# A change to a kernel

A Trainium2 kernel in Tile for eight cores. Each change is traced through the code before it is run; then its result is given, and at the end why.

## The inputs

From the reference program:

~~~python
D_MODEL = 2048
BATCH = 1
SEQ = 512
DEPTH = 1
N_META = 16
EPS = 1e-6
MLA_HEADS = 16
Q_LORA = 512
KV_LORA = 512
QK_NOPE = 128
QK_ROPE = 64
V_HEAD = 128
ROPE_THETA = 10000.0
Q_BLOCK = 128
SSM_WIDTH = 1024
SSM_GROUP = 16
SSM_GROUPS = SSM_WIDTH // SSM_GROUP
SSM_STATE = 64
DT_MIN = 1e-3
DT_MAX = 1e-1
N_BRANCH = 2
D_FF = -(-8 * D_MODEL // (3 * 256)) * 256
OFF_Q = Q_LORA
OFF_KV = OFF_Q + KV_LORA
OFF_KR = OFF_KV + QK_ROPE
OFF_U = OFF_KR + SSM_WIDTH
IN_WIDTH = OFF_U + N_BRANCH * D_MODEL
kernel_name = "hybrid_mla_s5_gated_block"
~~~

The reference program's inputs, by name, type and shape, before any split over the cores:

~~~text
x: bfloat16 [1, 512, 2048]
meta_tokens: bfloat16 [16, 2048]
norm_mix: bfloat16 [1, 2048]
w_in: bfloat16 [1, 2048, 6208]
norm_q: bfloat16 [1, 512]
w_q_up: bfloat16 [1, 512, 3072]
norm_kv: bfloat16 [1, 512]
w_kv_up: bfloat16 [1, 512, 4096]
w_attn_proj: bfloat16 [1, 2048, 2048]
ssm_lambda_re: bfloat16 [1, 64, 64]
ssm_lambda_im: bfloat16 [1, 64, 64]
ssm_log_step: bfloat16 [1, 64]
ssm_b_re: bfloat16 [1, 64, 64, 16]
ssm_b_im: bfloat16 [1, 64, 64, 16]
ssm_c_re: bfloat16 [1, 64, 16, 64]
ssm_c_im: bfloat16 [1, 64, 16, 64]
ssm_d: bfloat16 [1, 64, 16]
w_glu_val: bfloat16 [1, 1024, 2048]
w_glu_gate: bfloat16 [1, 1024, 2048]
w_out: bfloat16 [1, 2048, 2048]
norm_ffn: bfloat16 [1, 2048]
w_ffn_gate: bfloat16 [1, 2048, 5632]
w_ffn_up: bfloat16 [1, 2048, 5632]
w_ffn_down: bfloat16 [1, 5632, 2048]
norm_final: bfloat16 [2048]
~~~

## The kernel

This version passes the check below. Parts that the changes do not touch are left out, as marked.

~~~python
import math
import numpy as np
import concourse.bass as bass
from concourse import mybir
AF = mybir.ActivationFunctionType
ALU = mybir.AluOpType
AX = mybir.AxisListType
BF = mybir.dt.bfloat16
HF = mybir.dt.float16
F32 = mybir.dt.float32
ALL = ("core_a", "core_b", "hbm")
GROUPS = [list(range(8))]
D = 2048
T = 528
NT = 512
NM = 16
EPS = 1e-6
OFF_KR = 1024
OFF_U = 1088
OFF_G = 2112
FF = 704
NC = 132
INV2PI = 0.15915494309189535
TWOPI = 6.283185
MAGIC = 12582912.0
NEG = -1.0e30
def input_shard_spec():
    return {
        "w_q_up": (None, None, ALL),
        "w_kv_up": (None, None, ALL),
        "w_attn_proj": (None, None, ALL),
        "ssm_lambda_re": (None, ALL, None),
        "ssm_lambda_im": (None, ALL, None),
        "ssm_log_step": (None, ALL),
        "ssm_b_re": (None, ALL, None, None),
        "ssm_b_im": (None, ALL, None, None),
        "ssm_c_re": (None, ALL, None, None),
        "ssm_c_im": (None, ALL, None, None),
        "ssm_d": (None, ALL, None),
        "w_glu_val": (None, None, ALL),
        "w_glu_gate": (None, None, ALL),
        "w_out": (None, None, ALL),
        "norm_ffn": (None, ALL),
        "w_ffn_gate": (None, None, ALL),
        "w_ffn_up": (None, None, ALL),
        "w_ffn_down": (None, None, ALL),
        "norm_final": (ALL,),
    }
class Arena:
    def __init__(self, pool, limit):
        self.pool, self.limit, self.used = pool, limit, []
    def __call__(self, name, shape, dtype, life):
        size = int(np.prod(shape[1:])) * mybir.dt.size(dtype)
        size = (size + 31) // 32 * 32
        a, b = life
        busy = sorted((o, o + s) for o, s, x, y in self.used if not (y < a or b < x))
        off = 0
        for lo, hi in busy:
            if off + size <= lo:
                break
            off = max(off, hi)
        assert off + size <= self.limit, f"SBUF full at {name}: {off + size}"
        self.used.append((off, size, a, b))
        return self.pool.tile(shape, dtype, name=name, tag=name, offset=off)
def _host_tables():
    half = 32
    freqs = (10000.0 ** (-np.arange(half, dtype=np.float32) / half)).astype(np.float32)
    ang = np.arange(T, dtype=np.float32)[:, None] * freqs[None, :]
    c, s = np.cos(ang).T, np.sin(ang).T
    cos = np.concatenate([c, c, c, c], 0)
    sin = np.concatenate([-s, s, -s, s], 0)
    return np.concatenate([cos, sin], 1).astype(np.float16)
ORDERED = {mybir.EngineType.PE, mybir.EngineType.DVE, mybir.EngineType.Activation, mybir.EngineType.Pool}
def kernel(tc, ins, outs):
    with tc.manual_schedule(engines=ORDERED):
        _body(tc, ins, outs)
def _body(tc, ins, outs):
    nc = tc.nc
    out = outs[0]
    V, S, G, PE = nc.vector, nc.scalar, nc.gpsimd, nc.tensor
    pid = nc.partition_id()
    streams = [0]
    def gather(dst, src, pattern="R p f -> S p R f"):
        streams[0] += 1
        with tc.collective(replica_groups=GROUPS, shared_outs=[dst], sems=1, stream=f"s{streams[0] % 4}") as cc:
            (recv,) = cc.sems
            inc = cc.remote_dma_broadcast_einops(dst, src, remote_sem=recv, repeat=pattern)
            cc.wait_inc(recv, inc, acquire=[dst])
    def after(dma, inst):
        tc.add_manual_dep(dma.ins, inst.ins.name,
                          mybir.DependencyInfo(mybir.DependencyClass.Sync, mybir.DependencyReason.DATA), reason="order of loads")
    with tc.sbuf_pool(name="sb", bufs=1) as pool, tc.psum_pool(name="pp", bufs=1) as pp:
        al = Arena(pool, 207 * 1024)
        def P1(name="ps", dtype=F32, w=512):
            return pp.tile([128, w], dtype, tag="ps", bufs=4, name=name)
        def P2(name="ps2", dtype=F32, w=1024):
            return pp.tile([128, w], dtype, tag="ps2", bufs=2, name=name)
        gm = al("gm", [24, 128], BF, (0, 0))
        ident = al("ident", [128, 128], BF, (0, 99))
        identf = al("identf", [128, 128], F32, (0, 1))
        V.memset(ident[:], 0.0)
        V.memset(identf[:], 0.0)
        xm = al("xm", [NM, D], BF, (0, 0))
        warm = al("warm", [128, 512], BF, (0, 0))
        G.memset(warm[:], 0.0)
        for t in (ident, identf):
            G.affine_select(out=t[:], in_=t[:], compare_op=ALU.not_equal, fill=1.0, base=0,
                            pattern=[[-1, 128]], channel_multiplier=1)
        ones = al("ones", [128, 128], BF, (0, 99))
        V.memset(ones[:], 1.0)
        cst = al("cst", [128, 4], F32, (0, 99))
        for i, v in enumerate([EPS, -0.5 * math.log(192.0), 0.25 * TWOPI]):
            V.memset(cst[:, i:i + 1], v)
        c_eps, c_sc, c_q = cst[:, 0:1], cst[:, 1:2], cst[:, 2:3]
        w_in = ins["w_in"]
        xq = [al(f"xq{q}", [128, 4, 512], BF, (0, 0)) for q in range(4)]
        wqkv = [al(f"wqkv{q}", [128, 4, 128], BF, (0, 0)) for q in range(4)]
        def load_x(q):
            nc.sync.dma_start(out=xq[q][:], in_=ins["x"][0, :, 512 * q:512 * q + 512].rearrange("(i p) c -> p i c", p=128))
        def load_w(q):
            nc.sync.dma_start(out=wqkv[q][:], in_=w_in[0, 512 * q:512 * q + 512, bass.ds(pid * 128, 128)].rearrange("(k p) c -> p k c", p=128))
        for f, q in ((load_x, 0), (load_w, 0), (load_x, 1), (load_w, 1), (load_x, 2), (load_w, 2), (load_x, 3), (load_w, 3)):
            f(q)
        nc.scalar.dma_start(out=gm[0:16, :], in_=ins["norm_mix"][0, :].rearrange("(k p) -> k p", p=128))
        nc.scalar.dma_start(out=gm[16:20, :], in_=ins["norm_q"][0, :].rearrange("(k p) -> k p", p=128))
        nc.scalar.dma_start(out=gm[20:24, :], in_=ins["norm_kv"][0, :].rearrange("(k p) -> k p", p=128))
        nc.scalar.dma_start(out=xm[0:NM, :], in_=ins["meta_tokens"][:, :])
        ms = al("ms", [128, 256], BF, (0, 0))
        nc.scalar.dma_start(out=ms[:], in_=ins["meta_tokens"][:, :].rearrange("t (s c) -> (t s) c", s=8))
        S.preload_act_table_set("natural_log_exp_and_others")
        ropetab = nc.inline_tensor(_host_tables(), name="ropetab")
        L4 = (0, 4)
        lre = al("lre", [128, 4], BF, L4)
        lim = al("lim", [128, 4], BF, L4)
        lst = al("lst", [128, 4], BF, L4)
        nc.sync.dma_start(out=lre[:], in_=ins["ssm_lambda_re"][0].rearrange("(j g) n -> (g n) j", g=2))
        nc.sync.dma_start(out=lim[:], in_=ins["ssm_lambda_im"][0].rearrange("(j g) n -> (g n) j", g=2))
        for g2 in range(2):
            nc.sync.dma_start(out=lst[64 * g2:64 * g2 + 64, :], in_=ins["ssm_log_step"][0].rearrange("(j g) -> g j", g=2)[g2:g2 + 1].to_broadcast([64, 4]))
        wu = al("wu", [128, 16, 128], BF, (0, 2))
        def load_u(z):
            nc.sync.dma_start(out=wu[:, 8 * z:8 * z + 8], in_=w_in[0, 1024 * z:1024 * z + 1024, bass.ds(pid * 128 + OFF_U, 128)].rearrange("(k p) c -> p k c", p=128))
        wkr = al("wkr", [128, 16, 64], BF, (0, 2))
        nc.sync.dma_start(out=wkr[:], in_=w_in[0, :, OFF_KR:OFF_U].rearrange("(k p) c -> p k c", p=128))
        ropek = al("ropek", [128, 2, 66], HF, (0, 3))
        nc.sync.dma_start(out=ropek[:], in_=ropetab[:].rearrange("p (a t) -> p a t", a=2)[:, :, bass.ds(pid * 66, 66)])
        load_u(0)
        load_u(1)
        wg = al("wg", [128, 2, 16, 256], BF, (0, 4))
        def load_g(b, z):
            return nc.sync.dma_start(out=wg[:, b, 8 * z:8 * z + 8], in_=w_in[0, 1024 * z:1024 * z + 1024, bass.ds(pid * 256 + OFF_G + b * D, 256)].rearrange("(k p) c -> p k c", p=128))
        load_g(0, 0)
        load_g(0, 1)
        wq = al("wq", [128, 4, 384], BF, (0, 3))
        nc.sync.dma_start(out=wq[:], in_=ins["w_q_up"][0].rearrange("(k p) c -> p k c", p=128))
        bre = al("bre", [128, 4, 16], BF, L4)
        bim = al("bim", [128, 4, 16], BF, L4)
        cn = [al(f"cn{i}", [128, 2, 64], BF, L4) for i in range(2)]
        dbf = al("dbf", [128, 4], BF, L4)
        rope = al("rope", [128, 2, NT], HF, (0, 3))
        rope_d = lambda: nc.sync.dma_start(out=rope[:], in_=ropetab[:].rearrange("p (a t) -> p a t", a=2)[:, :, NM:T])
        selm = al("selm", [128, 16], F32, (0, 1))
        V.memset(selm[:], 1.0)
        G.affine_select(out=selm[:], in_=selm[:], compare_op=ALU.is_ge, fill=0.0, base=0, pattern=[[-8, 16]], channel_multiplier=1)
        G.affine_select(out=selm[:], in_=selm[:], compare_op=ALU.is_ge, fill=0.0, base=7, pattern=[[8, 16]], channel_multiplier=-1)
        wps = P1("wps")
        for _ in range(6):
            PE.matmul(wps[:], lhsT=warm[:, 0:128], rhs=warm[:], start=True, stop=True)
        gmf = al("gmf", [128, 24], F32, (0, 4))
        gmb = al("gmb", [128, 16], BF, (0, 2))
        glatf = al("glatf", [128, 1], F32, (0, 1))
        xT = al("xT", [128, 16, T], BF, (0, 2))
        hT = al("hT", [128, 16, T], BF, (1, 4))
        ss = al("ss", [128, 4, 4], F32, (0, 1))
        ssm = al("ssm", [128, 1], F32, (0, 1))
        junk = al("junk", [128, 512], BF, (0, 1))
        junk2 = al("junk2", [128, 512], BF, (0, 1))
        lat_ps = P2("latps")
        wqg = []
        def lat_mm(k):
            for c in range(2):
                PE.matmul(lat_ps[:, 512 * c:512 * c + 264], lhsT=wqg[k // 4][:, k % 4, :], rhs=xT[:, k, 264 * c:264 * c + 264],
                          start=(k == 0), stop=(k == 15))
        def square(q, i):
            S.activation(junk[:], xq[q][:, i, :], AF.Square, accum_out=ss[:, i, q:q + 1])
        mylat = al("mylat", [128, T + 76], HF, (0, 1))
        G.memset(mylat[:, T + 10:T + 76], 0.0)
        identh = al("identh", [128, 128], HF, (0, 3))
        V.tensor_copy(identh[:], ident[:])
        sst = al("sst", [128, 5], F32, (0, 1))
        V.memset(sst[:], 1.0)
        tri = al("tri", [128, 128], BF, (0, 4))
        Wr = al("Wr", [128, 4, 7, 32], BF, L4)
        Wi = al("Wi", [128, 4, 7, 32], BF, L4)
        ctr = al("ctr", [128, 4, 32], BF, L4)
        cti = al("cti", [128, 4, 32], BF, L4)
        qr = al("qr", [128, 2, NT], HF, (0, 4))
        vv = al("vv", [128, 5, 256], BF, (0, 4))
        pw = al("pw", [128, 8], F32, L4)
        cio = al("cio", [128, NC + 4], F32, L4)
        ioi = al("ioi", [128, NC], mybir.dt.int32, L4)
        def two(ap):
            return ap.rearrange("p (c n) -> p c n", c=2)
        def tiny(name, w=4):
            return al(name, [128, w], F32, L4)
        lr, li, st = tiny("lr"), tiny("li"), tiny("st")
        lrs, ph, kk_, tau, tau4 = tiny("lrs"), tiny("ph"), tiny("kk"), tiny("tau"), tiny("tau4")
        tm, lm, mg = tiny("tm", 28), tiny("lm", 28), tiny("mg", 28)
        cs, rn = tiny("cs", 56), tiny("rn", 56)
        rn4 = tiny("rn4")
        rb = al("rb", [128, T], F32, (1, 4))
        latsq = al("latsq", [128, T], BF, (1, 1))
        def v4(ap, b):
            return ap.rearrange("p (j m) -> p j m", j=4)
        def bc(ap, m):
            return ap.unsqueeze(2).to_broadcast([128, 4, m])
        den, t1, t2, nr = tiny("den"), tiny("t1"), tiny("t2"), tiny("nr")
        df = tiny("df")
        def scale_w(q):
            t = al(f"wqg{q}", [128, 4, 128], HF, (0, 0))
            G.tensor_tensor(t[:], wqkv[q][:], gmb[:, 4 * q:4 * q + 4].unsqueeze(2).to_broadcast([128, 4, 128]), ALU.mult)
            wqg.append(t)
        def s5_chain():
            m7 = pw[:, 0:7].unsqueeze(1).to_broadcast([128, 4, 7])
            S.activation(st[:], lst[:], AF.Exp)
            G.tensor_copy(lr[:], lre[:])
            G.tensor_copy(li[:], lim[:])
            G.tensor_tensor(ph[:], li[:], st[:], ALU.mult)
            G.tensor_tensor(lrs[:], lr[:], st[:], ALU.mult)
            G.tensor_scalar(kk_[:], ph[:], INV2PI, MAGIC, ALU.mult, ALU.add)
            G.tensor_tensor(v4(lm[:], 7), bc(lrs[:], 7), m7, ALU.mult)
            G.tensor_scalar(kk_[:], kk_[:], MAGIC, None, ALU.subtract)
            for c in (6.28125, 1.9340515136718750e-03, 1.2556659146887157e-06):
                G.tensor_scalar(t1[:], kk_[:], -c, None, ALU.mult)
                G.tensor_tensor(ph[:], t1[:], ph[:], ALU.add)
            G.tensor_scalar(tau[:], ph[:], INV2PI, None, ALU.mult)
            G.tensor_scalar(tau4[:], tau[:], 4.0, None, ALU.mult)
            G.tensor_tensor(v4(tm[:], 7), bc(tau[:], 7), m7, ALU.mult)
            G.tensor_scalar(rn4[:], tau4[:], MAGIC, None, ALU.add)
            G.tensor_scalar(cs[:, 0:28], tm[:], 0.25, None, ALU.add)
            G.tensor_scalar(rn4[:], rn4[:], MAGIC, None, ALU.subtract)
            G.tensor_copy(cs[:, 28:56], tm[:])
            G.tensor_tensor(tau4[:], tau4[:], rn4[:], ALU.subtract)
            G.tensor_scalar(rn[:], cs[:], MAGIC, None, ALU.add)
            G.tensor_scalar(rn[:], rn[:], MAGIC, None, ALU.subtract)
            G.tensor_tensor(cs[:], cs[:], rn[:], ALU.subtract)
        G.memset(tri[:], 0.0)
        G.affine_select(out=tri[:], in_=tri[:], compare_op=ALU.is_ge, fill=NEG, base=0,
                        pattern=[[-1, 128]], channel_multiplier=1)
        for t in (ctr, cti):
            G.memset(t[:], 0.0)
        G.memset(vv[:, 0, :], 0.0)
        for i, v in enumerate((1, 2, 3, 4, 3, 2, 1)):
            G.memset(pw[:, i:i + 1], float(v))
        G.iota(ioi[:], pattern=[[1, NC]], base=1, channel_multiplier=0)
        G.tensor_copy(cio[:, 0:NC], ioi[:])
        for k in range(16):
            q, kk = divmod(k, 4)
            tp = P1("tp", BF, 1024)
            for i in range(4):
                PE.transpose(tp[:, 128 * i:128 * i + 128], xq[q][:, i, 128 * kk:128 * kk + 128], ident[:])
            if kk == 0:
                for i in range((3, 3, 3, 3)[q]):
                    square(q, i)
                if q == 0:
                    S.activation(junk[:, 0:256], ms[:], AF.Square, accum_out=ssm[:])
            V.tensor_copy(xT[:, k, NM:T], tp[:, 0:NT])
            if k == 1:
                gps_ = P1("gmps", BF, 1024)
                PE.transpose(gps_[:, 0:24], gm[:], ident[0:24, 0:24])
                V.tensor_copy(gmb[:], gps_[:, 0:16])
                V.tensor_copy(gmf[:], gps_[:, 0:24])
                V.tensor_copy(glatf[:], gmf[:, bass.ds(pid + 16, 1)])
            if k == 1:
                tm_ = P1("tpm", BF, 1024)
                for m in range(16):
                    PE.transpose(tm_[:, NM * m:NM * m + NM], xm[:, 128 * m:128 * m + 128], ident[0:NM, 0:NM])
                for _ in range(2):
                    PE.matmul(wps[:], lhsT=warm[:, 0:128], rhs=warm[:], start=True, stop=True)
                V.tensor_copy(xT[:, :, 0:NM], tm_[:, 0:256].rearrange("p (k t) -> p k t", k=16))
            if k in (4, 8, 12):
                scale_w(q)
                if q == 1:
                    G.memset(Wr[:], 0.0)
            if k == 1:
                scale_w(0)
            if k == 13:
                s5_chain()
                G.memset(Wi[:], 0.0)
                G.memset(qr[:], 0.0)
            if kk == 1:
                for i in (3,):
                    V.scalar_tensor_tensor(junk2[:], xq[q][:, i, :], 1.0, xq[q][:, i, :], ALU.mult, ALU.mult, accum_out=ss[:, i, q:q + 1])
            if k == 12:
                psm = P1("psm")
                PE.matmul(psm[0:16, 0:1], lhsT=selm[:], rhs=ssm[:, 0:1], start=True, stop=True)
                V.tensor_copy(sst[0:16, 0:1], psm[0:16, 0:1])
            if k == 13:
                V.tensor_reduce(sst[:, 1:5], ss[:], AX.X, ALU.add)
                lnt = al("lnt", [128, 5], F32, (0, 1))
                rbt = al("rbt", [128, 5], F32, (0, 1))
                rb2t = al("rb2t", [128, 5], F32, (0, 3))
                rbp = al("rbp", [128, 2, 5], BF, (0, 1))
                S.activation(lnt[:], sst[:], AF.Ln, bias=c_eps, scale=1.0 / D)
                S.activation(rbt[:], lnt[:], AF.Exp, scale=-0.5)
                S.activation(rb2t[:], lnt[:], AF.Exp, scale=-1.0)
            for n in (k - 4,):
                if n >= 0:
                    lat_mm(n)
        V.tensor_copy(rbp[:, 0, :], rbt[:])
        V.tensor_tensor(rbp[:, 1, :], rbt[:], rbp[:, 0, :], ALU.subtract)
        lat_mm(12)
        lat_mm(13)
        lat_mm(14)
        lat_mm(15)
        ebm, eb = P1("ebm"), P1("eb")
        for z in range(2):
            PE.matmul(ebm[:, 0:NM], lhsT=rbp[:, z, 0:1].to_broadcast([128, 128]), rhs=ident[:, 0:NM], start=(z == 0), stop=(z == 1))
        for i in range(4):
            for z in range(2):
                PE.matmul(eb[:, 128 * i:128 * i + 128], lhsT=rbp[:, z, i + 1:i + 2].to_broadcast([128, 128]), rhs=ident[:], start=(z == 0), stop=(z == 1))
        latv = two(lat_ps[:])[:, :, 0:264]
        def hT_on(E, k):
            if E is S:
                S.activation(hT[:, k, :], xT[:, k, :], AF.Copy, scale=gmf[:, k:k + 1])
            else:
                V.tensor_scalar(hT[:, k, :], xT[:, k, :], gmf[:, k:k + 1], None, ALU.mult)
        hT_on(S, 3)
        hT_on(S, 4)
        S.activation(rb[:, 0:NM], ebm[:, 0:NM], AF.Copy)
        S.activation(rb[:, NM:264], eb[:, 0:248], AF.Copy)
        S.activation(rb[:, 264:T], eb[:, 248:512], AF.Copy)
        S.activation(two(latsq[:]), latv, AF.Square)
        hT_on(V, 0)
        wkg = al("wkg", [128, 16, 128], HF, (1, 2))
        V.tensor_tensor(wkg[:, :, 0:64], wkr[:], gmb[:].unsqueeze(2).to_broadcast([128, 16, 64]), ALU.mult)
        V.tensor_copy(wkg[:, :, 96:128], wkg[:, :, 0:32])
        V.tensor_copy(wkg[:, :, 64:96], wkg[:, :, 32:64])
        hT_on(V, 1)
        hT_on(V, 2)
        hT_on(V, 5)
        kr_ps = P1("krps")
        u_ps = P2("ups")
        order = [0, 3, 4, 1, 2, 8, 5, 6, 7, 9, 10, 15, 14, 11, 13, 12]
        def u_mm(n):
            k = order[n]
            for c in range(2):
                PE.matmul(u_ps[:, 512 * c:512 * c + 264], lhsT=wu[:, k, :], rhs=hT[:, k, 264 * c:264 * c + 264],
                          start=(n == 0), stop=(n == 15))
        hT_on(S, 8)
        for n in range(3):
            u_mm(n)
        for k in range(16):
            PE.matmul(kr_ps[:, 0:66], lhsT=wkg[:, k, :], rhs=xT[:, k, bass.ds(pid * 66, 66)], start=(k == 0), stop=(k == 15))
            if k == 10:
                u_mm(3)
        ka = al("ka", [64, 66], F32, (1, 3))
        kb = al("kb", [64, 66], F32, (1, 3))
        V.scalar_tensor_tensor(mylat[:, 0:264], lat_ps[:, 0:264], glatf[:, 0:1], rb[:, 0:264], ALU.mult, ALU.mult)
        V.scalar_tensor_tensor(mylat[:, 264:T], lat_ps[:, 512:776], glatf[:, 0:1], rb[:, 264:T], ALU.mult, ALU.mult)
        for k in (6, 7):
            hT_on(V, k)
        V.tensor_tensor(ka[:], kr_ps[0:64, 0:66], ropek[0:64, 0, :], ALU.mult)
        V.tensor_tensor(kb[:], kr_ps[64:128, 0:66], ropek[64:128, 1, :], ALU.mult)
        CH = [(0, 128)] + [(NM + 128 * i, NM + 128 * i + 128) for i in range(4)]
        st_ps = P1("stps")
        for c, (a, b) in enumerate(CH):
            PE.matmul(st_ps[:, c:c + 1], lhsT=latsq[:, a:b], rhs=ones[:, 0:1], start=True, stop=True)
        V.tensor_tensor(ka[:], ka[:], kb[:], ALU.add)
        mst = mylat[:, T:T + 10].bitcast(BF).rearrange("p (c z) -> p c z", z=2)
        V.tensor_copy(mst[:, :, 0], st_ps[:, 0:5])
        V.tensor_tensor(mylat[0:64, T + 10:T + 76], ka[:], rb[0:64, bass.ds(pid * 66, 66)], ALU.mult)
        mylat_i = V.tensor_tensor(mst[:, :, 1], st_ps[:, 0:5], mst[:, :, 0], ALU.subtract)
        lat = al("lat", [128, 8, T + 76], HF, (1, 3))
        gather(lat[:], mylat[:])
        S.activation(mg[:], lm[:], AF.Exp)
        for k in (9, 10, 11, 12):
            hT_on(S, k)
        hT_on(V, 15)
        hT_on(V, 14)
        hT_on(V, 13)
        for n in range(4, 16):
            u_mm(n)
        wqs = al("wqs", [128, 4, 128], BF, (0, 3))
        wqp = al("wqp", [128, 4, 128], BF, (0, 3))
        after(nc.sync.dma_start(out=bre[:], in_=ins["ssm_b_re"][0].rearrange("(j g) n p -> (g n) j p", g=2)), mylat_i)
        after(nc.sync.dma_start(out=bim[:], in_=ins["ssm_b_im"][0].rearrange("(j g) n p -> (g n) j p", g=2)), mylat_i)
        wkv = al("wkv", [128, 4, 512], BF, (1, 3))
        d = nc.sync.dma_start(out=wkv[:], in_=ins["w_kv_up"][0].rearrange("(k p) c -> p k c", p=128))
        after(d, mylat_i)
        for i, n in enumerate(("ssm_c_re", "ssm_c_im")):
            after(nc.sync.dma_start(out=cn[i][:], in_=ins[n][0].rearrange("g p n -> (g p) n").unsqueeze(1).to_broadcast([128, 2, 64])), mylat_i)
        for t in range(4):
            after(nc.sync.dma_start(out=dbf[32 * t:32 * t + 32, :], in_=ins["ssm_d"][0].rearrange("(j g) p -> (g p) j", g=2)), mylat_i)
        after(rope_d(), mylat_i)
        for b, z in ((1, 0), (1, 1)):
            after(load_g(b, z), mylat_i)
        wgu = [al(f"wgu{c}", [128, 4, 2 * FF], BF, ((4, 4, 5, 5)[c], 7)) for c in range(4)]
        def load_ffn(c, dep, parts=(0, 1, 2)):
            t = wgu[c]
            rows = slice(512 * c, 512 * c + 512)
            g_, u_ = ins["w_ffn_gate"][0, rows, :], ins["w_ffn_up"][0, rows, :]
            for n, (o, src) in enumerate(((t[:, :, 0:FF], g_), (t[:, :, FF:FF + 64], u_[:, 640:704]), (t[:, :, FF + 64:2 * FF], u_[:, 0:640]))):
                if n in parts:
                    d = nc.sync.dma_start(out=o, in_=src.rearrange("(k p) c -> p k c", p=128))
                    after(d, dep)
        krope = al("krope", [128, 8, 66], HF, (2, 4))
        krf = krope[:].rearrange("p r t -> p (r t)")
        uT = al("uT", [128, T], BF, (2, 4))
        U = al("U", [128, 4, NC], BF, (2, 4))
        EC = al("EC", [128, 4 * NC], BF, (1, 4))
        ES = al("ES", [128, 4 * NC], BF, (1, 4))
        tha = al("tha", [128, 4 * NC], F32, (1, 4))
        rnc = al("rnc", [128, 4 * NC], F32, (1, 4))
        rns = al("rns", [128, 4 * NC], F32, (1, 4))
        rho = al("rho", [128, 4, NC], F32, (1, 4))
        def s5_tables():
            V.tensor_tensor(v4(tha[:], NC), tau4[:].unsqueeze(2).to_broadcast([128, 4, NC]),
                            cio[:, 0:NC].unsqueeze(1).to_broadcast([128, 4, NC]), ALU.mult)
            for rr, a in ((rnc, 0.25), (rns, 0.0)):
                V.tensor_scalar(rr[:], tha[:], a, MAGIC, ALU.add, ALU.add)
                V.scalar_tensor_tensor(rr[:], rr[:], MAGIC, tha[:], ALU.subtract, ALU.subtract)
            V.tensor_copy(rho[:], v4(mg[:], 7)[:, :, 3:4].to_broadcast([128, 4, NC]))
            V.memset(rho[:, :, 0:1], 0.0)
            V.tensor_tensor(den[:], lr[:], lr[:], ALU.mult)
            V.tensor_tensor(t2[:], li[:], li[:], ALU.mult)
            V.tensor_tensor(den[:], den[:], t2[:], ALU.add)
            V.reciprocal(den[:], den[:])
        def s5_sin():
            S.activation(cs[:], cs[:], AF.Sin, scale=TWOPI)
            S.activation(EC[:], rnc[:], AF.Sin, scale=-TWOPI, bias=c_q)
            S.activation(ES[:], rns[:], AF.Sin, scale=-TWOPI)
            S.preload_act_table_set("natural_log_exp_and_others")
        ar, ai = tiny("ar", 28), tiny("ai", 28)
        cfr, cfi = tiny("cfr"), tiny("cfi")
        bbr, bbi = al("bbr", [128, 4, 16], F32, L4), al("bbi", [128, 4, 16], F32, L4)
        u1, u2 = al("u1", [128, 4, 16], F32, L4), al("u2", [128, 4, 16], F32, L4)
        u3, u4 = al("u3", [128, 4, 16], F32, L4), al("u4", [128, 4, 16], F32, L4)
        x1, x2 = al("x1", [128, 4, 3, 16], F32, (1, 4)), al("x2", [128, 4, 3, 16], F32, (1, 4))
        x3, x4 = al("x3", [128, 4, 3, 16], F32, (1, 4)), al("x4", [128, 4, 3, 16], F32, (1, 4))
        y1, y2 = al("y1", [128, 4, 4, 32], F32, (1, 4)), al("y2", [128, 4, 4, 32], F32, (1, 4))
        y3, y4 = al("y3", [128, 4, 4, 32], F32, (1, 4)), al("y4", [128, 4, 4, 32], F32, (1, 4))
        Vr = al("Vr", [128, 4, 4, 32], BF, (1, 4))
        Vi = al("Vi", [128, 4, 4, 32], BF, (1, 4))
        Mt = al("Mt", [128, 4, 128], BF, (1, 4))
        Wt = al("Wt", [128, 2, 4, 128], BF, (1, 4))
        def s5_b():
            G.tensor_tensor(ar[:], mg[:], cs[:, 0:28], ALU.mult)
            G.tensor_tensor(ai[:], mg[:], cs[:, 28:56], ALU.mult)
            a1r, a1i = v4(ar[:], 7)[:, :, 0], v4(ai[:], 7)[:, :, 0]
            G.tensor_scalar(nr[:], a1r, -1.0, None, ALU.add)
            G.tensor_tensor(t1[:], nr[:], lr[:], ALU.mult)
            G.tensor_tensor(t2[:], a1i, li[:], ALU.mult)
            G.tensor_tensor(cfr[:], t1[:], t2[:], ALU.add)
            G.tensor_tensor(cfr[:], cfr[:], den[:], ALU.mult)
            G.tensor_tensor(t1[:], a1i, lr[:], ALU.mult)
            G.tensor_tensor(t2[:], nr[:], li[:], ALU.mult)
            G.tensor_tensor(cfi[:], t1[:], t2[:], ALU.subtract)
            G.tensor_tensor(cfi[:], cfi[:], den[:], ALU.mult)
            G.tensor_tensor(u1[:], bc(cfr[:], 16), bre[:], ALU.mult)
            G.tensor_tensor(u2[:], bc(cfi[:], 16), bim[:], ALU.mult)
            G.tensor_tensor(u3[:], bc(cfr[:], 16), bim[:], ALU.mult)
            G.tensor_tensor(u4[:], bc(cfi[:], 16), bre[:], ALU.mult)
            G.tensor_tensor(bbr[:], u1[:], u2[:], ALU.subtract)
            G.tensor_tensor(bbi[:], u3[:], u4[:], ALU.add)
            arb = v4(ar[:], 7)[:, :, 4:7].unsqueeze(3).to_broadcast([128, 4, 3, 16])
            aib = v4(ai[:], 7)[:, :, 4:7].unsqueeze(3).to_broadcast([128, 4, 3, 16])
            br3 = bbr[:].unsqueeze(2).to_broadcast([128, 4, 3, 16])
            bi3 = bbi[:].unsqueeze(2).to_broadcast([128, 4, 3, 16])
            G.tensor_tensor(x1[:], arb, br3, ALU.mult)
            G.tensor_tensor(x2[:], aib, bi3, ALU.mult)
            G.tensor_tensor(x3[:], arb, bi3, ALU.mult)
            G.tensor_tensor(x4[:], aib, br3, ALU.mult)
            for g2 in range(2):
                rows, cols = slice(64 * g2, 64 * g2 + 64), slice(16 * g2, 16 * g2 + 16)
                G.tensor_tensor(Wr[rows, :, 0:3, cols], x1[rows], x2[rows], ALU.subtract)
                G.tensor_copy(Wr[rows, :, 3, cols], bbr[rows])
                G.tensor_tensor(Wi[rows, :, 0:3, cols], x3[rows], x4[rows], ALU.add)
                G.tensor_copy(Wi[rows, :, 3, cols], bbi[rows])
        def s5_c():
            arb = v4(ar[:], 7)[:, :, 0:4].unsqueeze(3).to_broadcast([128, 4, 4, 32])
            aib = v4(ai[:], 7)[:, :, 0:4].unsqueeze(3).to_broadcast([128, 4, 4, 32])
            cr4 = ctr[:].unsqueeze(2).to_broadcast([128, 4, 4, 32])
            ci4 = cti[:].unsqueeze(2).to_broadcast([128, 4, 4, 32])
            G.tensor_copy(df[:], dbf[:])
            G.tensor_tensor(y1[:], arb, cr4, ALU.mult)
            G.tensor_tensor(y2[:], aib, ci4, ALU.mult)
            G.tensor_tensor(y3[:], arb, ci4, ALU.mult)
            G.tensor_tensor(y4[:], aib, cr4, ALU.mult)
            G.tensor_tensor(Vr[:], y1[:], y2[:], ALU.add)
            G.tensor_tensor(Vi[:], y3[:], y4[:], ALU.subtract)
        def s5_dd():
            for j in range(4):
                V.tensor_scalar(dd[:, j, :], ident[:], df[:, j:j + 1], None, ALU.mult)
        def s5_ct():
            ctp = P2("ctp", BF, 2048)
            for i in range(2):
                PE.transpose(ctp[:, 1024 * i:1024 * i + 128], cn[i][:].rearrange("p a n -> p (a n)"), ident[:])
            for i, ct in enumerate((ctr, cti)):
                tp = ctp[:, 1024 * i:1024 * i + 128]
                for g2 in range(2):
                    rows = slice(64 * g2, 64 * g2 + 64)
                    S.activation(ct[rows, :, 16 * g2:16 * g2 + 16],
                                 tp[rows, 0:128].rearrange("p (j c) -> p j c", j=4)[:, :, 16 * g2:16 * g2 + 16],
                                 AF.Copy, scale=1.0 if i == 0 else -1.0)
        def s5_wt():
            for i, w in enumerate((Wr, Wi)):
                tp = P1("wtp", BF, 1024)
                for j in range(4):
                    PE.transpose(tp[:, 128 * j:128 * j + 128], w[:, j, 0:4, :].rearrange("p i c -> p (i c)"), ident[:])
                S.activation(Wt[:, i].rearrange("p j c -> p (j c)"), tp[:, 0:512], AF.Copy)
        mpsl = []
        def s5_mt_mm():
            mps = P1("mps")
            mpsl.append(mps)
            PE.matmul(mps[:], lhsT=ident[:], rhs=dd[:].rearrange("p j c -> p (j c)"), start=True, stop=False)
            for j in range(4):
                for t in range(4):
                    o = mps[:, 128 * j + 32 * t:128 * j + 32 * t + 32]
                    PE.matmul(o, lhsT=Wr[:, j, 3 - t:7 - t, :], rhs=ctr[:, j, :], start=False, stop=False)
                    PE.matmul(o, lhsT=Wi[:, j, 3 - t:7 - t, :], rhs=cti[:, j, :], start=False, stop=(j == 3 and t == 3))
        dd = al("dd", [128, 4, 128], BF, (1, 4))
        def s5_mt():
            S.activation(Mt[:].rearrange("p j c -> p (j c)"), mpsl[0][:], AF.Copy)
        LS = (3, 4)
# ... lines 526 to 530 left out
        def s5_inject():
            for i, dst in enumerate((wrb, wib)):
                ps = P2("wps2")
                for j in range(4):
                    o = 512 * (j // 2) + NC * (j % 2)
                    PE.matmul(ps[:, o:o + NC], lhsT=Wt[:, i, j, :], rhs=U[:, j, :], start=True, stop=True)
                S.activation(two(dst[:]), two(ps[:])[:, :, 0:264], AF.Copy)
        def scan_a():
            V.tensor_tensor(sa[:], wrb[:], EC[:], ALU.mult)
            V.tensor_tensor(sb[:], wib[:], ES[:], ALU.mult)
            G.tensor_tensor(sc[:], wib[:], EC[:], ALU.mult)
            G.tensor_tensor(sd[:], wrb[:], ES[:], ALU.mult)
            V.tensor_tensor(wr2[:], sa[:], sb[:], ALU.add)
            G.tensor_tensor(wi2[:], sc[:], sd[:], ALU.subtract)
        def scan_b(i):
            rf_ = rho[:].rearrange("p j c -> p (j c)")
            V.tensor_tensor_scan((wrb, wib)[i][:], rf_, (wr2, wi2)[i][:], 0.0, ALU.mult, ALU.add)
        def scan_c():
            V.tensor_tensor(sa[:], wrb[:], EC[:], ALU.mult)
            V.tensor_tensor(sb[:], wib[:], ES[:], ALU.mult)
            G.tensor_tensor(sc[:], wrb[:], ES[:], ALU.mult)
            G.tensor_tensor(sd[:], wib[:], EC[:], ALU.mult)
            V.tensor_tensor(Xr[:].rearrange("p j c -> p (j c)"), sa[:], sb[:], ALU.subtract)
        def scan_d():
            V.tensor_tensor(Xi[:].rearrange("p j c -> p (j c)"), sc[:], sd[:], ALU.add)
# ... lines 556 to 558 left out
        def s5_y():
            y_ps = P1("yps")
            for j in range(4):
                o = y_ps[:, 128 * j:128 * j + 128]
                PE.matmul(o, lhsT=Mt[:, j, :], rhs=U[:, j, 4:NC], start=True, stop=False)
                PE.matmul(o, lhsT=Vr[:, j].rearrange("p t c -> p (t c)"), rhs=Xr[:, j, 3:NC - 1], start=False, stop=False)
                PE.matmul(o, lhsT=Vi[:, j].rearrange("p t c -> p (t c)"), rhs=Xi[:, j, 3:NC - 1], start=False, stop=True)
            return y_ps
        def s5_out(y_ps):
            S.activation(gy[:], y_ps[:], AF.Gelu_apprx_tanh)
            for j in range(4):
                for t in range(4):
                    E = (G, V, S, V)[t]
                    r = (E.copy if E is S else E.tensor_copy)(yT[32 * j:32 * j + 32, :].rearrange("p (c t) -> p c t", t=4)[:, :, t],
                                      gy[32 * t:32 * t + 32, 128 * j:128 * j + 128])
            gather(yag[:], yT[:])
            return r
# ... lines 576 to 578 left out
        def gate(n, lo=0, hi=8):
            bj, part_ = divmod(n, 2)
            b, j = divmod(bj, 2)
            if part_ == 0 and lo == 0:
                gate_ps[bj] = P1("gps")
            ps = gate_ps[bj]
            for k in range(8 * part_ + lo, 8 * part_ + hi):
                PE.matmul(ps[:], lhsT=wg[:, b, k, 128 * j:128 * j + 128], rhs=hT[:, k, NM:T], start=(k == 0), stop=(k == 15))
        def gate_out(bj):
            gate_n.append(V.tensor_tensor(zg[:, bj, :], gate_ps[bj][:], rb[:, NM:T], ALU.mult))
        rq = al("rq", [128, NT], HF, (3, 3))
        rkv = al("rkv", [128, T], HF, (3, 3))
# ... lines 591 to 593 left out
        SS = al("SS", [128, 2, 5], F32, (3, 3))
# ... lines 595 to 598 left out
        VT = CH
        def up_q(lhs):
            ps = P1("qps")
            for k in range(4):
                PE.matmul(ps[:], lhsT=lhs(k), rhs=lat[:, k, NM:T], start=(k == 0), stop=(k == 3))
            return ps
        def up_k(h):
            ps = P2("kps")
            for k in range(4):
                for c in range(2):
                    PE.matmul(ps[:, 512 * c:512 * c + 264], lhsT=wkv[:, k, 256 * h:256 * h + 128],
                              rhs=lat[:, 4 + k, 264 * c:264 * c + 264], start=(k == 0), stop=(k == 3))
            V.tensor_tensor(two(kn[:, h, :]), two(ps[:])[:, :, 0:264], two(rkv[:]), ALU.mult)
        wv = wkv[:].rearrange("p k (h c) -> p k h c", h=2)
        wide = []
        def up_v(i):
            a, b = VT[i]
            if i == 0:
                wide.append(P2("vps"))
            ps = wide[0][:, 512 * i:512 * i + 512] if i < 2 else P1("vps")
            for k in range(4):
                PE.matmul(ps[:, 0:256], lhsT=lat[:, 4 + k, a:b], rhs=wv[:, k, :, 128:256], start=(k == 0), stop=(k == 3))
            return ps
        def v_out(i, ps):
            n = NM if i == 0 else 128
            S.activation(vv[0:n, i, :], ps[0:n, 0:256], AF.Copy, scale=rv[0:n, i:i + 1])
        s5_tables()
# ... lines 626 to 633 left out
        V.tensor_tensor(SS[:], SS[:], rb2t[:].unsqueeze(1).to_broadcast([128, 2, 5]), ALU.mult)
        V.tensor_tensor(two(uT[:]), two(u_ps[:])[:, :, 0:264], two(rb[:]), ALU.mult)
        s5_b()
        def s5_u(js):
          for j in js:
            for t in range(4):
                (S.copy if t < 3 else G.tensor_copy)(U[32 * t:32 * t + 32, j, :], uT[32 * j:32 * j + 32, :].rearrange("p (c t) -> p c t", t=4)[:, :, t])
# ... lines 641 to 644 left out
        s5_u(range(3))
        qs_ps = P1("qsps")
        for i in range(4):
            PE.matmul(qs_ps[:, 128 * i:128 * i + 128], lhsT=rqt[:, i + 1:i + 2].to_broadcast([128, 128]), rhs=identh[:], start=True, stop=True)
        ks_ps = P2("ksps")
        for i in range(4):
            PE.matmul(ks_ps[:, 128 * i:128 * i + 128], lhsT=rkt[:, i + 1:i + 2].to_broadcast([128, 128]), rhs=identh[:], start=True, stop=True)
        PE.matmul(ks_ps[:, 512:512 + NM], lhsT=rkt[:, 0:1].to_broadcast([128, 128]), rhs=identh[:, 0:NM], start=True, stop=True)
        S.activation(rq[:], qs_ps[:], AF.Copy)
        S.activation(rkv[:, NM:T], ks_ps[:, 0:512], AF.Copy)
        S.activation(rkv[:, 0:NM], ks_ps[:, 512:512 + NM], AF.Copy)
        src5 = wq[:].rearrange("p k (h c) -> p k h c", h=2)
        dst5 = wqs[:].rearrange("p k (h c) -> p k h c", h=2)
# ... lines 658 to 684 left out
        PT = [al(f"PT{h}", [128, 5, NT], BF, (3, 4)) for h in range(2)]
        Pts = {}
        def score(t):
            h, i = divmod(t, 4)
            W = 144 + 128 * i
# ... lines 690 to 692 left out
            for a, b in [(0, min(W, 512)), (512, W)]:
                if a >= b:
                    continue
                PE.matmul(sps[:, a:b], lhsT=qn[:, h, qsl], rhs=kn[:, h, a:b], start=True, stop=False)
                PE.matmul(sps[:, a:b], lhsT=qr[:, h, qsl], rhs=krf[:, a:b], start=False, stop=False)
                m0 = 16 + 128 * i
                x, y = max(a, m0), b
                PE.matmul(sps[:, x:y], lhsT=ident[:], rhs=tri[:, x - m0:y - m0], start=False, stop=True)
            Pt = al(f"P{t}", [128, W], BF, (3, 4))
            mx = al(f"mx{h}{i}", [128, 1], F32, (3, 4))
            V.tensor_reduce(mx[:], sps[:, 0:W], AX.X, ALU.max, negate=True)
            sm = al(f"sm{h}{i}", [128, 1], F32, (3, 4))
            S.activation(Pt[:, 0:W], sps[:, 0:W], AF.Exp, bias=mx[:, 0:1], accum_out=sm[:, 0:1])
            Pts[t] = (Pt, sm, W)
        def norm(t):
            Pt, sm, W = Pts[t]
            V.reciprocal(sm[:], sm[:])
            return V.tensor_scalar(Pt[:, 0:W], Pt[:, 0:W], sm[:, 0:1], None, ALU.mult)
        def trans(t, E="S"):
            h, i = divmod(t, 4)
            nb = i + 2
            tp = P1("ptp", BF, 1024)
            for b in range(nb):
                a, z = CH[b]
                PE.transpose(tp[:, 128 * b:128 * b + 128], Pts[t][0][:, a:z], ident[:])
            dst = PT[h][:, 0:nb, 128 * i:128 * i + 128]
# ... lines 719 to 723 left out
        def pv(h, E="S"):
            ops = P1("ops")
            for b in range(5):
                q0 = 128 * max(b - 1, 0)
                PE.matmul(ops[:, q0:NT], lhsT=vv[:, b, 128 * h:128 * h + 128], rhs=PT[h][:, b, q0:NT], start=(b == 0), stop=(b == 4))
            mine = al(f"attnm{h}", [128, NT], BF, (3, 4))
            r = S.activation(mine[:], ops[:], AF.Copy) if E == "S" else V.tensor_copy(mine[:], ops[:])
            gather(attn[h][:], mine[:])
            return r
# ... lines 733 to 735 left out
        wglu = al("wglu", [128, 2, 8, 256], BF, (1, 5))
        for b, n in enumerate(("w_glu_val", "w_glu_gate")):
            d = nc.sync.dma_start(out=wglu[:, b], in_=ins[n][0].rearrange("(k p) c -> p k c", p=128))
            after(d, mylat_i)
# ... lines 740 to 742 left out
        xo = al("xo", [128, 4, 256], BF, (1, 6))
        d = nc.sync.dma_start(out=xo[:], in_=ins["x"][0, :, bass.ds(pid * 256, 256)].rearrange("(i p) c -> p i c", p=128))
        after(d, mylat_i)
        gffn = al("gffn", [128, 2], BF, (1, 6))
# ... lines 747 to 809 left out
        HT = NT // 2
        def ht(s):
            return slice(HT * s, HT * s + HT)
        def jj(ap):
            return ap.rearrange("p (j t) -> p j t", j=2)
        mix = [[al(f"mix{s}{j}", [128, 8, HT], BF, (5, 6)) for j in range(2)] for s in range(2)]
        def proj(s, js=(0, 1), hs=(0, 1), pss=None):
            pss = pss or {j: P1("aps") for j in js}
            for h in hs:
                for j in js:
                    for r in range(8):
                        PE.matmul(pss[j][:, 0:HT], lhsT=wproj[:, 2 * r + h, 128 * j:128 * j + 128],
                                  rhs=attn[h][:, r, ht(s)], start=(h == 0 and r == 0), stop=(h == 1 and r == 7))
            return pss
        glu_i = []
        def glu(s):
            pss = []
            for b in (1, 0):
                ps = P1(f"glu{b}")
                for j in range(2):
                    for r in range(8):
# ... lines 831 to 840 left out
        def side(s, tg, vps):
            V.tensor_tensor(so[s][:], tg[:], vps[:], ALU.mult)
        def mixout(s, j, aps):
            c = slice(HT * j, HT * j + HT)
            V.tensor_tensor(mm[s][:, c], aps[j][:, 0:HT], tz[:, j, ht(s)], ALU.mult)
            r = V.tensor_tensor(mm[s][:, c], mm[s][:, c], so[s][:, c], ALU.add)
            gather(mix[s][j][:], mm[s][:, c])
            return r
# ... lines 849 to 853 left out
        def oproj(s, between=None):
            ps = P1("hps")
            for j in range(2):
                if j == 1 and between:
# ... lines 858 to 875 left out
        def stats2(s, sq2):
            s2ps = P1("s2ps")
            for j in range(2):
                PE.matmul(s2ps[:, 0:HT], lhsT=ones[:], rhs=sq2[:, j, :], start=(j == 0), stop=(j == 1))
            mp2 = al(f"mp2{s}", [1, 2 * HT], BF, (6, 6))
            V.tensor_copy(mp2[:, 0:HT], s2ps[0:1, 0:HT])
            V.tensor_tensor(mp2[:, HT:2 * HT], s2ps[0:1, 0:HT], mp2[:, 0:HT], ALU.subtract)
            gather(part2[s][:], mp2[:], "R p f -> S (R p) f")
        rff = [al(f"rff{s}", [128, HT], F32, (6, 7)) for s in range(2)]
        def rstd2(s):
            rps = P2("rps")
            for a in range(2):
                PE.matmul(rps[:, 0:HT], lhsT=ones[0:8, :], rhs=part2[s][:, HT * a:HT * a + HT], start=(a == 0), stop=(a == 1))
            S.activation(rff[s][:], rps[:, 0:HT], AF.Ln, bias=c_eps, scale=1.0 / D)
            S.activation(rff[s][:], rff[s][:], AF.Exp, scale=-0.5)
# ... lines 891 to 907 left out
        def ffmm(ps, c, s, width=128):
            for r in range(8):
                for j in range(2):
                    k = 2 * r + j
                    PE.matmul(ps, lhsT=wgu[k // 4][:, k % 4, c:c + 128], rhs=h2ag[s][:, r, j, :], start=(k == 0), stop=(k == 15))
        def ffn_mm(n, s):
            ps = P1("fps")
            if n == 5:
                ffmm(ps[:, 0:HT], 640, s)
            else:
                ffmm(ps[:, 0:HT], 128 * n, s)
                ffmm(ps[:, HT:NT], 768 + 128 * n, s)
            return ps
        SLOT = {0: ("a", 0), 1: ("a", 1), 2: ("b", 0), 3: ("b", 1), 4: ("c", 0)}
# ... lines 922 to 951 left out
        def merge5(s):
            t, m = ffag[(5, s)]
            for two_ in range(2):
                G.tensor_copy(m[64 * two_:64 * two_ + 64], t[:].rearrange("p (r two) t -> p two r t", two=2)[:, two_])
# ... lines 956 to 1002 left out
        def down(i):
            ps = P1("dps")
            o = ps[:, 0:256]
            down_mm(i, o, 0, 256)
# ... lines 1007 to 1016 left out
        def down_split(i, between):
            fs = []
            for h in range(2):
                ps = P1("dps")
                o = ps[:, 0:128]
                down_mm(i, o, 128 * h, 128)
# ... lines 1023 to 1035 left out
        def tail(i, fin):
# ... lines 1037 to 1053 left out
            def scale(E, dst, src):
                if E is S:
                    S.activation(dst, src, AF.Copy, scale=rs[:, 0:1])
                else:
                    E.tensor_scalar(dst, src, rs[:, 0:1], None, ALU.mult)
            for a, b, E in ((0, 3, V), (6, 8, S), (3, 6, V)):
# ... lines 1060 to 1064 left out
                Q = nc.scalar if split and E is S else nc.sync
# ... lines 1066 to 1076 left out
~~~

## The check

Each version is built for the chip and then run in the instruction-level simulator with its race detector on. The run must end, and the outputs must be finite and agree with the reference within bounds. A version can fail by a data race, a semaphore race, a deadlock, NaN or inf, wrong values, a read of memory that it has not written, or a refusal by the build. The simulator fills memory that was never written with NaN and refuses most reads of bytes that still belong to an earlier tile. Tile gives a tile its slot at its first write; tiles of one tag take their slots in the order in which the code first writes them, while other ready work may be reordered; a deadlock over slots is found when the kernel is built. The race detector takes semaphore waits and drains, with what follows from them, as order. Queue order serves between TensorE's matmuls and transposes, except in the row-tile case below; on another engine it does not order a compute instruction's write after an earlier compute instruction's read, whatever the distance. It also counts as data races, when nothing orders them, two engines on one PSUM bank and 32-partition quadrant, reads included; two matmuls from different row tiles of one tiling mode into one bank and quadrant; and two Pool instructions in which different Q7 cores both read or both write the same 16 partitions, the cores being counted from each operand's start partition. A wait on an engine's compute instruction covers its earlier compute instructions. Most reads of SBUF or PSUM bytes last written under another tensor's name are refused, padding included.

## Change 1, to the kernel above

~~~diff
--- before.py
+++ after.py
@@ -140,11 +140,11 @@
         wu = al("wu", [128, 16, 128], BF, (0, 2))
         def load_u(z):
             nc.sync.dma_start(out=wu[:, 8 * z:8 * z + 8], in_=w_in[0, 1024 * z:1024 * z + 1024, bass.ds(pid * 128 + OFF_U, 128)].rearrange("(k p) c -> p k c", p=128))
+        load_u(0)
         wkr = al("wkr", [128, 16, 64], BF, (0, 2))
         nc.sync.dma_start(out=wkr[:], in_=w_in[0, :, OFF_KR:OFF_U].rearrange("(k p) c -> p k c", p=128))
         ropek = al("ropek", [128, 2, 66], HF, (0, 3))
         nc.sync.dma_start(out=ropek[:], in_=ropetab[:].rearrange("p (a t) -> p a t", a=2)[:, :, bass.ds(pid * 66, 66)])
-        load_u(0)
         load_u(1)
         wg = al("wg", [128, 2, 16, 256], BF, (0, 4))
         def load_g(b, z):
@@ -332,40 +332,39 @@
         S.activation(rb[:, 264:T], eb[:, 248:512], AF.Copy)
         S.activation(two(latsq[:]), latv, AF.Square)
         hT_on(V, 0)
+        hT_on(V, 1)
+        hT_on(V, 2)
         wkg = al("wkg", [128, 16, 128], HF, (1, 2))
         V.tensor_tensor(wkg[:, :, 0:64], wkr[:], gmb[:].unsqueeze(2).to_broadcast([128, 16, 64]), ALU.mult)
         V.tensor_copy(wkg[:, :, 96:128], wkg[:, :, 0:32])
         V.tensor_copy(wkg[:, :, 64:96], wkg[:, :, 32:64])
-        hT_on(V, 1)
-        hT_on(V, 2)
-        hT_on(V, 5)
+        for k in (5, 6, 7, 15, 14):
+            hT_on(V, k)
         kr_ps = P1("krps")
         u_ps = P2("ups")
-        order = [0, 3, 4, 1, 2, 8, 5, 6, 7, 9, 10, 15, 14, 11, 13, 12]
+        order = [0, 1, 3, 2, 4, 5, 6, 8, 7, 15, 9, 14, 10, 11, 13, 12]
         def u_mm(n):
             k = order[n]
             for c in range(2):
                 PE.matmul(u_ps[:, 512 * c:512 * c + 264], lhsT=wu[:, k, :], rhs=hT[:, k, 264 * c:264 * c + 264],
                           start=(n == 0), stop=(n == 15))
         hT_on(S, 8)
-        for n in range(3):
+        for n in range(5):
             u_mm(n)
+        CH = [(0, 128)] + [(NM + 128 * i, NM + 128 * i + 128) for i in range(4)]
+        st_ps = P1("stps")
+        for c, (a, b) in enumerate(CH):
+            PE.matmul(st_ps[:, c:c + 1], lhsT=latsq[:, a:b], rhs=ones[:, 0:1], start=True, stop=True)
         for k in range(16):
             PE.matmul(kr_ps[:, 0:66], lhsT=wkg[:, k, :], rhs=xT[:, k, bass.ds(pid * 66, 66)], start=(k == 0), stop=(k == 15))
-            if k == 10:
-                u_mm(3)
+            if k in (3, 6, 9, 12):
+                u_mm(5 + (k - 3) // 3)
         ka = al("ka", [64, 66], F32, (1, 3))
         kb = al("kb", [64, 66], F32, (1, 3))
         V.scalar_tensor_tensor(mylat[:, 0:264], lat_ps[:, 0:264], glatf[:, 0:1], rb[:, 0:264], ALU.mult, ALU.mult)
         V.scalar_tensor_tensor(mylat[:, 264:T], lat_ps[:, 512:776], glatf[:, 0:1], rb[:, 264:T], ALU.mult, ALU.mult)
-        for k in (6, 7):
-            hT_on(V, k)
         V.tensor_tensor(ka[:], kr_ps[0:64, 0:66], ropek[0:64, 0, :], ALU.mult)
         V.tensor_tensor(kb[:], kr_ps[64:128, 0:66], ropek[64:128, 1, :], ALU.mult)
-        CH = [(0, 128)] + [(NM + 128 * i, NM + 128 * i + 128) for i in range(4)]
-        st_ps = P1("stps")
-        for c, (a, b) in enumerate(CH):
-            PE.matmul(st_ps[:, c:c + 1], lhsT=latsq[:, a:b], rhs=ones[:, 0:1], start=True, stop=True)
         V.tensor_tensor(ka[:], ka[:], kb[:], ALU.add)
         mst = mylat[:, T:T + 10].bitcast(BF).rearrange("p (c z) -> p c z", z=2)
         V.tensor_copy(mst[:, :, 0], st_ps[:, 0:5])
@@ -376,10 +375,8 @@
         S.activation(mg[:], lm[:], AF.Exp)
         for k in (9, 10, 11, 12):
             hT_on(S, k)
-        hT_on(V, 15)
-        hT_on(V, 14)
         hT_on(V, 13)
-        for n in range(4, 16):
+        for n in range(9, 16):
             u_mm(n)
         wqs = al("wqs", [128, 4, 128], BF, (0, 3))
         wqp = al("wqp", [128, 4, 128], BF, (0, 3))
~~~

### Trace

1. The hunks in order.
   - Hunk 1: `load_u(0)` moves ahead of the `wkr` and `ropek` loads. It touches `wu[:, 0:8]` and the sync DMA queue.
   - Hunk 2a: VectorE now writes `hT` columns 1 and 2 before the three `wkg` writes, and 5, 6, 7, 15, 14 after them.
   - Hunk 2b: `order` is permuted, and five `u_mm` calls precede the `kr` loop instead of three.
   - Hunk 2c: `CH`, `st_ps` (tag `ps`, one bank) and its five matmuls move ahead of the `kr_ps` matmuls.
   - Hunk 2d: inside the `kr` loop, `u_mm(5 + (k - 3) // 3)` runs at k = 3, 6, 9, 12 instead of `u_mm(3)` at k = 10.
   - Hunk 2e: the later VectorE `hT` writes of 6 and 7 are removed.
   - Hunk 3: the later writes of 15 and 14 are removed, and the final loop starts at 9.

2. Hunk 1. `wu = al("wu", ...)` and `def load_u` both stand above the new call, and `load_u` itself allocates nothing. The sequence of `al` calls is therefore unchanged (`wu`, `wkr`, `ropek`, `wg`), and so is every Arena offset. The three DMAs write three different tiles, and their readers (`u_mm`, the `wkg` multiply, the `ka` and `kb` multiplies) carry tile dependencies on those writes. The Trainium skill's DMA page says that two DMAs are not ordered by their queue, but neither load reads what the other writes. No hazard arises.

3. Coverage of `order`. The new list is `[0, 1, 3, 2, 4, 5, 6, 8, 7, 15, 9, 14, 10, 11, 13, 12]`: sixteen entries, each of 0 to 15 once. Calls to `u_mm`:
   - `range(5)` gives n = 0..4, columns 0, 1, 3, 2, 4.
   - The loop gives k=3 → n=5, k=6 → n=6, k=9 → n=7, k=12 → n=8, columns 5, 6, 8, 7.
   - `range(9, 16)` gives n = 9..15, columns 15, 9, 14, 10, 11, 13, 12.
   Every n occurs once and in ascending order. `start=(n == 0)` is the first matmul in each of the two `u_ps` banks and `stop=(n == 15)` the last. The sum is the same apart from fp32 rounding order.

4. Coverage of `hT`. ScalarE writes 3, 4, 8, 9, 10, 11, 12. VectorE writes 0, 1, 2, then 5, 6, 7, 15, 14, then 13. That is all sixteen, each once. The gate matmuls printed later read `hT[:, k, NM:T]` for all k and find each one written.

5. Is any column read by PE before the code writes it? For n = 0..4, columns 0, 1 and 2 come from the VectorE lines above and 3 and 4 from `hT_on(S, 3)` and `hT_on(S, 4)`. For n = 5..8, columns 5, 6 and 7 come from `for k in (5, 6, 7, 15, 14)` and column 8 from `hT_on(S, 8)`, which stands just before `for n in range(5)`. For n = 9..15, columns 15 and 14 are already written, 9 to 12 come from ScalarE, and 13 from `hT_on(V, 13)`, all above the last loop. Every read follows its write in the code, so a read-after-write dependency is recorded for each.

6. Can the ordered engines wait in a cycle? PE, DVE, Activation and Pool keep program order.
   - PE: `u_mm(0..4)`, then `st_ps` on `latsq`, then `kr` with `u_mm(5..8)` between.
   - VectorE up to `hT_on(V, 14)` needs `xT`, `gmf`, `gmb`, `wkr` and its own results, all produced before PE's new block. None of it waits on `u_ps`, `st_ps` or `kr_ps`.
   - ScalarE runs 3, 4, the three `rb` copies, `latsq`, then 8; these need `ebm`, `eb` and `lat_ps`, which PE finishes earlier.
   So PE at k = 12 waits on column 7, whose writer has no wait on `kr_ps`. VectorE reaches `ka` after the `mylat` multiplies, which need only `lat_ps`, `glatf` and `rb`. The graph is acyclic.

7. Slots of tag `ps`. The tile call for `kr_ps` still comes first, but `st_ps` is now written first, so it takes its slot first. Preceding first writes run `tp` 14, `tp` 15, `ebm`, `eb`, filling four slots. `st_ps` needs the slot that `tp` 14 leaves, and `kr_ps` the one `tp` 15 leaves; both are freed by `V.tensor_copy(xT[:, k, NM:T], tp[:, 0:NT])`, which VectorE runs before anything in this block. `wps` has its last access at k = 1, and `psm` is freed by the `sst` copy at k = 12. Both new tiles find slots.

8. What holds the next tiles of the tag? `ebm` and `eb` are freed by the ScalarE `rb` copies, `kr_ps` by the `kb` multiply and `st_ps` by `mylat_i`. Those VectorE instructions depend only on PE matmuls already issued and on DVE predecessors, so later PE tiles waiting for these slots cannot block them.

9. PSUM sharing while the groups interleave. `st_ps`, `kr_ps` and the two-bank `u_ps` are separate live tiles, hence separate banks. The Trainium skill's PSUM page says that a starting matmul clears written-bits over its bank and quadrants; a `u_mm` between `kr` matmuls therefore leaves the `kr` bits alone. In `st_ps` five `start=True, stop=True` matmuls write columns 0 to 4 of one bank; each is a complete group, data is not cleared, and nothing accumulates afterwards. `lat_ps`, read by VectorE meanwhile, is the other `ps2` slot, so no second engine meets PE in a bank.

10. Bytes behind `st_ps`. `latsq` is written by `S.activation(two(latsq[:]), latv, AF.Square)` and covers all 528 columns; the slices of `CH` end at 528. `ones` was set at the start. `CH` is now defined before its first use and remains visible to `VT = CH` and `trans`. The lifetime of `latsq`, `(1, 1)`, ends sooner in time, which only releases its bytes earlier to phase-2 tiles.

11. Is `wkg` disturbed? Its three VectorE writes keep their order, with the second and third copying from 0:64. Tile gives the same-engine dependency its wait; the skill's VectorE page says that the DRAIN after each op does not make a same-engine read-after-write safe. `kr` reads `wkg` after all three. The `al` sequence `wkg`, `ka`, `kb`, `lat` is unchanged, so there is no new overlap. The first write of `hT` is still `hT_on(S, 3)`, so its claim on older bytes is unchanged too.

12. The reads at the end. `mst[:, :, 0]` copies `st_ps[:, 0:5]` after the `ka` add, and `mylat_i` subtracts from the same columns; both depend on the st matmuls. `gather(lat[:], mylat[:])` still follows every `mylat` write, and every `after(..., mylat_i)` names an instruction made earlier. Nothing that was removed carried a unique dependency: the removed `hT_on` calls all reappear above.

13. Weighing. No fault appears in the hunks. Left-out regions include further `ps` users, but the order of release in step 8 gives them no cycle. The riskiest new access is `u_mm(8)` at k = 12 reading `hT[:, 7]` inside the `kr` loop; it is closed by `for k in (5, 6, 7, 15, 14): hT_on(V, k)`, which stands on VectorE before every instruction that waits on `kr_ps`. The forecast is that the version passes.

Verdict before the run: it passes the check (chance of passing: 95 in 100).

### Result

The version passed the check.

## Why change 1 passed

A near version read memory that it had not written, or went out of bounds:

~~~text
concourse.bass_interp.WorkerFailure: Worker process crashed during simulation: 1 (exit code 1), 2 (exit code 1), 3 (exit code 1), 4 (exit code 1), 5 (exit code 1), 6 (exit code 1), 7 (exit code 1), 8 (exit code 1)
Worker 1 raised RuntimeError: Attempt to read data for sbuf tensor hT_192 (id: 41) accessed memory that's potentially conflicting with
- xq1_130 (line 64, id: 14)
(The other workers' errors are in this exception's `raised`, and on stderr.)
~~~

From that version to this one:

~~~diff
--- before.py
+++ after.py
@@ -339,7 +339,9 @@
         V.tensor_copy(wkg[:, :, 96:128], wkg[:, :, 0:32])
         V.tensor_copy(wkg[:, :, 64:96], wkg[:, :, 32:64])
+        for k in (5, 6, 7, 15, 14):
+            hT_on(V, k)
         kr_ps = P1("krps")
         u_ps = P2("ups")
-        order = [0, 1, 3, 2, 4, 8, 5, 6, 7, 15, 9, 14, 10, 11, 13, 12]
+        order = [0, 1, 3, 2, 4, 5, 6, 8, 7, 15, 9, 14, 10, 11, 13, 12]
         def u_mm(n):
             k = order[n]
@@ -360,6 +362,4 @@
         ka = al("ka", [64, 66], F32, (1, 3))
         kb = al("kb", [64, 66], F32, (1, 3))
-        for k in (5, 6, 7, 15, 14):
-            hT_on(V, k)
         V.scalar_tensor_tensor(mylat[:, 0:264], lat_ps[:, 0:264], glatf[:, 0:1], rb[:, 0:264], ALU.mult, ALU.mult)
         V.scalar_tensor_tensor(mylat[:, 264:T], lat_ps[:, 512:776], glatf[:, 0:1], rb[:, 264:T], ALU.mult, ALU.mult)
~~~

The riskiest change is that PE now takes `hT` columns 5, 6, 8 and 7 inside the `kr` loop, through `u_mm(5 + (k - 3) // 3)` at k = 3, 6, 9 and 12. The lines that keep this right are `for k in (5, 6, 7, 15, 14):` / `hT_on(V, k)`, and, for column 8, `hT_on(S, 8)`; all stand above that loop, so each of those columns is written in the code before the matmul that reads it.

The near version has the same five writes below `kb = al("kb", [64, 66], F32, (1, 3))`, after the `kr` loop. Its `order` gives n = 5 column 8, which `hT_on(S, 8)` had written, but n = 6, 7 and 8 give columns 5, 6 and 7, which nothing had written yet. Tile follows the order in which the code accesses a tile, so such a read gets no wait on the later write.

`hT` has life `(1, 4)` and `xq1` has `(0, 0)`, so the Arena may give both the same bytes. The message bears that out: a read of `hT_192` met bytes still belonging to `xq1_130`. Likely the first such read is column 5 at k = 6; the message does not name the column. The refusal of stale bytes is the check's rule and the message's.

The trace in hindsight. Step 5 decided it: it set each column beside its writer, for n = 0..4, 5..8 and 9..15, and the recount agrees. Step 6 adds that VectorE reaches those writes without waiting on `kr_ps`, and step 13 names `hT[:, 7]` at k = 12, one of the three columns that the near version reads too early. Only step 8 is inexact: besides PE matmuls and DVE predecessors, the `kb` multiply also reads `ropek`, which a DMA loads; that load was issued well above and waits on none of these tiles, so the step's conclusion stands. Step 7 counts slots without the left-out lines, but all `ps` tiles up to `st_ps` are printed. The pass settles the doubt on slots, since a deadlock over slots is found when the kernel is built, and the doubt on the interleaved groups for the simulator only; the chip was not run.

To carry over. When matmuls are moved earlier between other matmuls, map each new position through its index list to the column it reads, and check that the write of that column stands above it in the code.
